# A change to a kernel

A Trainium2 kernel in Tile for eight cores. Each change is traced through the code before it is run; then its result is given, and at the end why.

## The inputs

From the reference program:

~~~python
D_MODEL = 1024
BATCH = 1
SEQ = 1024
DEPTH = 1
HEAD_DIM = 64
N_Q_HEADS = 8
N_KV_HEADS = 2
GROUP = N_Q_HEADS // N_KV_HEADS
WINDOW = 128
BLOCK = 128
ATTN_WIDTH = N_Q_HEADS * HEAD_DIM
KV_WIDTH = N_KV_HEADS * HEAD_DIM
CONV_WIDTH_CH = 512
CONV_TAPS = 3
MIX_WIDTH = ATTN_WIDTH + CONV_WIDTH_CH
IN_WIDTH = ATTN_WIDTH + 2 * KV_WIDTH + 3 * CONV_WIDTH_CH
D_FF = 2816
EPS = 1e-6
NEG_INF = -1e30
kernel_name = "hybrid_swa_sink_shortconv_convffn"
_drawn_inputs = setup_float32
def setup_float32(seed: int = 0) -> dict:
    key = jax.random.key(0)
    ks = jax.random.split(key, 16)
    f = jnp.float32
    L = DEPTH
    def gain(k, n):
        return jnp.ones((L, n), f) + 0.05 * jax.random.normal(k, (L, n), f)
    return {
        "x": jax.random.normal(ks[0], (BATCH, SEQ, D_MODEL), f),
        "attn_norm_w": gain(ks[1], D_MODEL),
        "w_in": jax.random.normal(ks[2], (L, D_MODEL, IN_WIDTH), f) * D_MODEL ** -0.5,
        "q_norm_w": gain(ks[3], HEAD_DIM),
        "k_norm_w": gain(ks[4], HEAD_DIM),
        "sinks": 0.5 * jax.random.normal(ks[5], (L, N_Q_HEADS), f),
        "conv_mix_w": jax.random.normal(ks[6], (L, CONV_TAPS, CONV_WIDTH_CH), f) * CONV_TAPS ** -0.5,
        "attn_out_norm_w": gain(ks[7], ATTN_WIDTH),
        "conv_out_norm_w": gain(ks[8], CONV_WIDTH_CH),
        "w_out": jax.random.normal(ks[9], (L, MIX_WIDTH, D_MODEL), f) * MIX_WIDTH ** -0.5,
        "ffn_norm_w": gain(ks[10], D_MODEL),
        "w_up": jax.random.normal(ks[11], (L, D_MODEL, 2 * D_FF), f) * D_MODEL ** -0.5,
        "ffn_conv_w": jax.random.normal(ks[12], (L, CONV_TAPS, 2 * D_FF), f) * CONV_TAPS ** -0.5,
        "w_down": jax.random.normal(ks[13], (L, D_FF, D_MODEL), f) * D_FF ** -0.5,
    }
def setup_float32(seed=0):
    import zlib
    import numpy as np
    out = dict(_drawn_inputs(seed))
    spreads = {}
    factors = {'sinks': 8.0}
    for name, (base, spread) in spreads.items():
        noise = np.random.default_rng([zlib.crc32(name.encode()), seed]).standard_normal(out[name].shape)
        drawn = base * np.exp(spread * noise) if base else spread * noise
        out[name] = __import__('jax').numpy.asarray(drawn.astype(out[name].dtype))
    for name, factor in factors.items():
        out[name] = (out[name] * factor).astype(out[name].dtype)
    return out
def setup_inputs():
    return {k: jnp.asarray(v).astype(jnp.bfloat16) for k, v in setup_float32(0).items()}
~~~

## The kernel

This version passes the check below.

~~~python
import numpy as np
import ml_dtypes
from concourse import bass, mybir
from concourse.libnrt import (
    PhysicalAddress,
    get_dma_mask_from_physical,
    logical_to_physical_core_id,
)
BF = mybir.dt.bfloat16
F32 = mybir.dt.float32
ALU = mybir.AluOpType
ACTF = mybir.ActivationFunctionType
AX = mybir.AxisListType
ET = mybir.EngineType
EPS = 1e-6
NEG = -1e30
def input_shard_spec():
    hb = "hbm"
    return {
        "sinks": (None, hb),
        "conv_mix_w": (None, None, hb),
        "attn_out_norm_w": (None, hb),
        "conv_out_norm_w": (None, hb),
        "w_down": (None, hb, None),
    }
C_MASK0, C_MASK1, C_COL = 128, 384, 640
def _tables():
    q = np.arange(128)[:, None]
    k = np.arange(256)[None, :]
    rel = q + 128 - k
    band = (rel >= 0) & (rel < 128)
    tab = np.zeros((4, 128, 642), np.float32)
    tab[:, :, 0:128] = np.eye(128)
    for s in range(4):
        tab[s, :, C_MASK0:C_MASK1] = np.where(band & ((k >= 128) | (s > 0)), 0.0, NEG)
        tab[s, :, C_MASK1:C_COL] = np.where(band, 0.0, NEG)
        tab[s, :, C_COL] = s > 0
    return tab.astype(ml_dtypes.bfloat16)
def _peer(arm, rank):
    base = arm.logical - arm.logical % 8
    phys = logical_to_physical_core_id(base + rank, 0, trn_type="TRN2")
    pa = PhysicalAddress.from_phys(phys)
    return pa, get_dma_mask_from_physical(arm.pa.phys, phys)
def kernel(tc, ins, outs):
    nc = tc.nc
    out = outs[0][0]
    x_d = ins["x"][0]
    win_d = ins["w_in"][0].rearrange("(kt p) f -> p kt f", p=128)
    wup_d = ins["w_up"][0].rearrange("(kt p) f -> p kt f", p=128)
    wdn_d = ins["w_down"][0].rearrange("(j p) f -> p j f", p=128)
    wout_d = ins["w_out"][0]
    tab_d = nc.inline_tensor(_tables(), name="const_tab")
    def rank_vals(eng):
        pid = eng.partition_id()
        h = pid % 2
        s = pid // 2
        return h, s
    sp_h, sp_s = rank_vals(nc.sync)
    gp_h, gp_s = rank_vals(nc.gpsimd)
    dv_h, dv_s = rank_vals(nc.vector)
    ac_h, ac_s = rank_vals(nc.scalar)
    from contextlib import ExitStack
    with ExitStack() as es:
        sb = es.enter_context(tc.sbuf_pool(name="sb", bufs=1))
        wk = es.enter_context(tc.sbuf_pool(name="wk", bufs=2))
        jk = es.enter_context(tc.sbuf_pool(name="jk", bufs=1))
        fw = es.enter_context(tc.sbuf_pool(name="fw", bufs=3))
        pbig = es.enter_context(tc.psum_pool(name="pbig", bufs=2))
        pone = es.enter_context(tc.psum_pool(name="pone", bufs=4))
        T = lambda shape, dt, name: sb.tile(shape, dt, name=name)
        ssr = [T([128, 8, 2], F32, f"ssr{t}") for t in range(2)]
        pr = [T([128, 1024], BF, f"pr{t}") for t in range(2)]
        hal = T([128, 8, 16], BF, "hal")
        dr = [T([128, 512], BF, f"dr{t}") for t in range(2)]
        gath = [T([128, 8, 512], BF, f"gath{t}") for t in range(2)]
        ctab = T([128, 642], BF, "ctab")
        ident = ctab[:, 0:128]
        mask = [ctab[:, C_MASK0:C_MASK1], ctab[:, C_MASK1:C_COL]]
        valid_t = T([128, 1], F32, "valid_t")
        ones = T([128, 1], BF, "ones")
        sinkb = T([128, 4], F32, "sinkb")
        prm = T([94, 128], BF, "prm")
        gA = T([128, 94], F32, "gA")
        gB = gA[:, 18:94]
        gqk = T([128, 1], F32, "gqk")
        x = [T([128, 1024], BF, f"x{t}") for t in range(3)]
        def load(eng, out_, in_):
            return eng.dma_start(out=out_, in_=in_)
        load(nc.scalar, ctab[:], tab_d[bass.ds(ac_s, 1), :, :].rearrange("a p f -> (a p) f"))
        load(nc.sync, x[1][:], x_d[bass.ds(sp_s * 256 + 128, 128), :])
        load(nc.scalar, x[0][:], x_d[bass.ds(ac_s * 256, 128), :])
        for i, nm in ((0, "attn_norm_w"), (8, "ffn_norm_w")):
            load(nc.gpsimd, prm[i : i + 8, :], ins[nm][0].rearrange("(k p) -> k p", p=128))
        for i, nm in ((16, "q_norm_w"), (17, "k_norm_w")):
            load(nc.gpsimd, prm[i : i + 1, :].rearrange("o (r d) -> o r d", r=2), ins[nm][0:1, :].unsqueeze(1).to_broadcast([1, 2, 64]))
        load(nc.gpsimd, prm[18:20, :], ins["attn_out_norm_w"][0].rearrange("(k p) -> k p", p=128))
        load(nc.gpsimd, prm[20:22, :], ins["conv_out_norm_w"][0].rearrange("(k p) -> k p", p=128))
        load(nc.gpsimd, prm[22:28, :], ins["conv_mix_w"][0].rearrange("t (k p) -> (t k) p", p=128))
        load(nc.gpsimd, sinkb[:], ins["sinks"][0].partition_broadcast(128))
        for a in range(2):
            for t3 in range(3):
                r0 = 28 + a * 33 + t3 * 11
                load(
                    nc.gpsimd,
                    prm[r0 : r0 + 11, :],
                    ins["ffn_conv_w"][0, t3, bass.ds(gp_h * 1408 + a * 2816, 1408)].rearrange("(j p) -> j p", p=128),
                )
        nc.gpsimd.memset(ones[:], 1.0)
        nc.vector.tensor_copy(valid_t[:], ctab[:, C_COL : C_COL + 1])
        valid = valid_t[:]
        wqkv = T([128, 8, 384], BF, "wqkv")
        wcv = T([128, 8, 768], BF, "wcv")
        wo = T([128, 4, 1024], BF, "wo")
        wup = [T([128, 8, 1408], BF, f"wup{a}") for a in range(2)]
        wdn = T([128, 11, 1024], BF, "wdn")
        nc.sync.dma_start(out=wqkv[:, :, 256:320], in_=win_d[:, :, bass.ds(sp_h * 64 + 512, 64)])
        nc.sync.dma_start(out=wqkv[:, :, 320:384], in_=win_d[:, :, bass.ds(sp_h * 64 + 640, 64)])
        nc.sync.dma_start(out=wqkv[:, :, 0:256], in_=win_d[:, :, bass.ds(sp_h * 256, 256)])
        nc.sync.dma_start(
            out=x[2][:],
            in_=x_d[bass.ds(((sp_s * 2 + 7) % 8) * 128, 128), :],
        )
        for i, c0 in enumerate((1280, 1792, 768)):
            nc.sync.dma_start(out=wcv[:, :, i * 256 : i * 256 + 256], in_=win_d[:, :, bass.ds(sp_h * 256 + c0, 256)])
        for i in range(2):
            nc.sync.dma_start(
                out=wo[:, i * 2 : i * 2 + 2, :],
                in_=wout_d[bass.ds(sp_h * 256 + i * 512, 256), :].rearrange("(k p) f -> p k f", p=128),
            )
        paced = []
        def paced_load(out_, in_):
            d = nc.sync.dma_start(out=out_, in_=in_)
            if len(paced) >= 3:
                tc.add_manual_dep(
                    d.ins,
                    paced[-3].ins.name,
                    mybir.DependencyInfo(mybir.DependencyClass.Sync, mybir.DependencyReason.DATA),
                    reason="bounded load backlog",
                )
            paced.append(d)
        for j0 in range(0, 11, 2):
            nj = min(2, 11 - j0)
            for a in range(2):
                paced_load(
                    wup[a][:, :, j0 * 128 : (j0 + nj) * 128],
                    wup_d[:, :, bass.ds(sp_h * 1408 + (a * 2816 + j0 * 128), nj * 128)],
                )
        for q in range(2):
            c0 = (1 - sp_h) * 512 if q == 0 else sp_h * 512
            for j0 in range(0, 11, 4):
                nj = min(4, 11 - j0)
                paced_load(wdn[:, j0 : j0 + nj, q * 512 : q * 512 + 512], wdn_d[:, j0 : j0 + nj, bass.ds(c0, 512)])
        pA = pone.tile([128, 94], BF, name="pA", tag="one")
        nc.tensor.transpose(pA[:], prm[:], ident[0:94, 0:94])
        nc.vector.tensor_copy(gA[:], pA[:])
        nc.vector.tensor_tensor(gqk[:], gA[:, 16:17], gA[:, 17:18], ALU.mult)
        hT = T([128, 8, 384], BF, "hT")
        kbd = T([128, 2, 384], BF, "kbd")
        vv = T([128, 3, 64], BF, "vv")
        nc.gpsimd.memset(kbd[:], 0.0)
        h2T = T([128, 8, 258], BF, "h2T")
        eps = T([128, 1], F32, "eps")
        nc.gpsimd.memset(eps[:], EPS)
        mhalf = T([128, 1], F32, "mhalf")
        nc.gpsimd.memset(mhalf[:], -0.5)
        def rsqrt_act(dst, src, scale):
            nc.scalar.activation(dst, src, ACTF.Ln, scale=scale, bias=eps[:])
            nc.scalar.activation(dst, dst, ACTF.Exp, scale=-0.5)
        def rsqrt_pool(dst, src, scale):
            nc.vector.tensor_scalar(dst, src, scale, EPS, ALU.mult, ALU.add)
            nc.gpsimd.tensor_tensor(dst, dst, mhalf[:], ALU.pow)
        def rows_to_T(xt, ss, rsqrt, gain, dstT, tok0, extra=None):
            r = wk.tile([128, 1], F32, name="r")
            rsqrt(r[:], ss[:], 1.0 / 1024)
            dg = wk.tile([128, 128], BF, name="dg")
            nc.vector.tensor_scalar(dg[:], ident, r[:], None, ALU.mult)
            if extra is not None:
                dg2 = wk.tile([128, 128], BF, name="dg2")
                nc.vector.tensor_scalar(dg2[:], dg[:], extra, None, ALU.mult)
                dg = dg2
            ps = pbig.tile([128, 8, 128], F32, name="psT", tag="big")
            for k in range(8):
                nc.tensor.matmul(ps[:, k, :], lhsT=xt[:, k * 128 : k * 128 + 128], rhs=dg[:], start=True, stop=True)
            nc.vector.tensor_tensor(
                dstT[:, 0:4, tok0 : tok0 + 128],
                ps[:, 0:4, :],
                gain[:, 0:4].unsqueeze(2).to_broadcast([128, 4, 128]),
                ALU.mult,
            )
            for k in range(4, 8):
                nc.scalar.activation(dstT[:, k, tok0 : tok0 + 128], ps[:, k, :], ACTF.Copy, scale=gain[:, k : k + 1])
        def stage_x(t):
            junk = jk.tile([128, 1024], BF, name="junk")
            ss = wk.tile([128, 1], F32, name="ss")
            nc.scalar.activation(junk[:], x[t][:], ACTF.Square, accum_out=ss[:])
            tok0 = (t + 1) * 128 if t < 2 else 0
            rows_to_T(x[t], ss, rsqrt_act, gA[:, 0:8], hT, tok0, extra=valid if t == 2 else None)
        qTs = [T([128, 2, 128], BF, f"qT{t}") for t in range(2)]
        def stage_qkv(t):
            blk = t + 1 if t < 2 else 0
            tok0 = blk * 128
            c0 = 0 if t < 2 else 256
            ps = pone.tile([128, 384], F32, name="psq", tag="one")
            for k in range(8):
                nc.tensor.matmul(
                    ps[:, c0:384], lhsT=hT[:, k, tok0 : tok0 + 128], rhs=wqkv[:, k, c0:384], start=(k == 0), stop=(k == 7)
                )
            nh = 5 if t < 2 else 1
            f0 = 0 if t < 2 else 256
            sq = wk.tile([128, 5, 64], F32, name="sq")
            nc.scalar.activation(sq[:, 0:nh, :], ps[:, f0:320].rearrange("p (a d) -> p a d", d=64), ACTF.Square)
            nc.scalar.activation(vv[:, blk, :], ps[:, 320:384], ACTF.Copy)
            s5 = wk.tile([128, 5], F32, name="s5")
            nc.vector.tensor_reduce(s5[:, 0:nh], sq[:, 0:nh, :], AX.X, ALU.add)
            r5 = wk.tile([128, 5], F32, name="r5")
            rsqrt_act(r5[:, 0:nh], s5[:, 0:nh], 1.0 / 64)
            qk = wk.tile([128, 6, 64], BF, name="qk")
            a0 = 0 if t < 2 else 4
            nc.vector.tensor_tensor(
                qk[:, a0:5, :],
                ps[:, f0:320].rearrange("p (a d) -> p a d", d=64),
                r5[:, 0:nh].unsqueeze(2).to_broadcast([128, nh, 64]),
                ALU.mult,
            )
            nc.scalar.activation(qk[:, 5, :], ps[:, 256:320], ACTF.Copy, scale=r5[:, nh - 1 : nh])
            pt = pone.tile([128, 3, 128], BF, name="pt", tag="one")
            for i in range(0 if t < 2 else 2, 3):
                nc.tensor.transpose(pt[:, i, :], qk[:, 2 * i : 2 * i + 2, :].rearrange("p a d -> p (a d)"), ident)
            for i in range(2):
                pp = slice(i * 64, i * 64 + 64)
                nc.vector.tensor_scalar(kbd[pp, i, tok0 : tok0 + 128], pt[pp, 2, :], gqk[pp, :], None, ALU.mult)
            if t < 2:
                nc.scalar.activation(qTs[t][:], pt[:, 0:2, :], ACTF.Copy)
        aT = [T([128, 2, 128], BF, f"aT{t}") for t in range(2)]
        ssl = [T([128, 2], F32, f"ssl{t}") for t in range(2)]
        def stage_att(t):
            k0 = t * 128
            S = pbig.tile([128, 4, 256], F32, name="S", tag="big")
            m4 = wk.tile([128, 4], F32, name="m4")
            nm = wk.tile([128, 4], F32, name="nm")
            l4 = wk.tile([128, 4], F32, name="l4")
            P = wk.tile([128, 4, 256], BF, name="P")
            for hp in range(2):
                hs = slice(2 * hp, 2 * hp + 2)
                nc.tensor.matmul(S[:, hs, :], lhsT=qTs[t][:, hp, :], rhs=kbd[:, :, k0 : k0 + 256], start=True, stop=False)
                nc.tensor.matmul(
                    S[:, hs, :], lhsT=ident, rhs=mask[t].unsqueeze(1).to_broadcast([128, 2, 256]), start=False, stop=True
                )
                nc.vector.tensor_reduce(m4[:, hs], S[:, hs, :], AX.X, ALU.max)
                nc.vector.scalar_tensor_tensor(nm[:, hs], m4[:, hs], -0.125, nsink[:, hs], ALU.mult, ALU.min)
                for hd in (2 * hp, 2 * hp + 1):
                    nc.scalar.activation(
                        P[:, hd, :], S[:, hd, :], ACTF.Exp, bias=nm[:, hd : hd + 1], scale=0.125, accum_out=l4[:, hd : hd + 1]
                    )
            e4 = wk.tile([128, 4], F32, name="e4")
            nc.vector.tensor_tensor(e4[:], sinkb[:], nm[:], ALU.add)
            nc.scalar.activation(e4[:], e4[:], ACTF.Exp)
            nc.vector.tensor_tensor(l4[:], l4[:], e4[:], ALU.add)
            rl = wk.tile([128, 4], F32, name="rl")
            nc.vector.reciprocal(rl[:], l4[:])
            pP = pone.tile([128, 4, 2, 128], BF, name="pP", tag="one")
            PT = wk.tile([128, 4, 2, 128], BF, name="PT")
            for hp in range(2):
                hs = slice(2 * hp, 2 * hp + 2)
                for hd in (2 * hp, 2 * hp + 1):
                    for j in range(2):
                        nc.tensor.transpose(pP[:, hd, j, :], P[:, hd, j * 128 : j * 128 + 128], ident)
            nc.vector.tensor_copy(PT[:, 0:2], pP[:, 0:2])
            nc.scalar.activation(PT[:, 2:4], pP[:, 2:4], ACTF.Copy)
            O = pone.tile([128, 4, 64], F32, name="O", tag="one")
            for hd in range(4):
                for j in range(2):
                    nc.tensor.matmul(O[:, hd, :], lhsT=PT[:, hd, j, :], rhs=vv[:, t + j, :], start=(j == 0), stop=(j == 1))
            a = wk.tile([128, 4, 64], BF, name="a")
            nc.vector.tensor_tensor(a[:], O[:], rl[:].unsqueeze(2).to_broadcast([128, 4, 64]), ALU.mult)
            junk = jk.tile([128, 256], BF, name="junk")
            nc.scalar.activation(
                junk[:], a[:].rearrange("p a d -> p (a d)"), ACTF.Square, accum_out=ssl[t][:, 0:1]
            )
            pa = pone.tile([128, 2, 128], BF, name="pa", tag="one")
            for i in range(2):
                nc.tensor.transpose(pa[:, i, :], a[:, 2 * i : 2 * i + 2, :].rearrange("p a d -> p (a d)"), ident)
            for i in range(2):
                nc.scalar.activation(aT[t][:, i, :], pa[:, i, :], ACTF.Copy, scale=gB[:, i : i + 1])
        cw = [T([128, 2, 128], BF, f"cw{t}") for t in range(2)]
        def stage_conv(t):
            tok0 = 128 + t * 128
            sqc = wk.tile([128, 2, 128], BF, name="sqc")
            for ct in range(2):
                ps = pone.tile([128, 3, 130], F32, name="psc", tag="one")
                for i in range(3):
                    lo = 2 if i == 2 else 0
                    for k in range(8):
                        nc.tensor.matmul(
                            ps[:, i, lo:130],
                            lhsT=wcv[:, k, i * 256 + ct * 128 : i * 256 + ct * 128 + 128],
                            rhs=hT[:, k, tok0 - 2 + lo : tok0 + 128],
                            start=(k == 0),
                            stop=(k == 7),
                        )
                z = wk.tile([128, 130], F32, name="z")
                zc = wk.tile([128, 130], F32, name="zc")
                nc.scalar.activation(zc[:], ps[:, 0, :], ACTF.Copy)
                nc.vector.tensor_tensor(z[:], zc[:], ps[:, 1, :], ALU.mult)
                y = wk.tile([128, 128], F32, name="y")
                w = lambda tap: gB[:, 4 + tap * 2 + ct : 5 + tap * 2 + ct]
                nc.scalar.activation(y[:], z[:, 2:130], ACTF.Copy, scale=w(2))
                nc.vector.scalar_tensor_tensor(y[:], z[:, 1:129], w(1), y[:], ALU.mult, ALU.add)
                nc.vector.scalar_tensor_tensor(y[:], z[:, 0:128], w(0), y[:], ALU.mult, ALU.add)
                c = wk.tile([128, 128], F32, name="c")
                nc.vector.tensor_tensor(c[:], y[:], ps[:, 2, 2:130], ALU.mult)
                nc.scalar.activation(sqc[:, ct, :], c[:], ACTF.Square)
                nc.scalar.activation(cw[t][:, ct, :], c[:], ACTF.Copy, scale=gB[:, 2 + ct : 3 + ct])
            psn = pone.tile([128, 1], F32, name="psn", tag="one")
            for ct in range(2):
                nc.tensor.matmul(psn[:], lhsT=sqc[:, ct, :], rhs=ones[:], start=(ct == 0), stop=(ct == 1))
            nc.vector.tensor_copy(ssl[t][:, 1:2], psn[:])
        Pb = [T([128, 1024], BF, f"Pb{t}") for t in range(2)]
        x1 = [T([128, 1024], BF, f"x1{t}") for t in range(2)]
        rr = [T([128, 2], F32, f"rr{t}") for t in range(2)]
        act = T([128, 11, 256], BF, "act")
        dsend = [T([128, 512], BF, f"dsend{t}") for t in range(2)]
        xr = [T([128, 512], F32, f"xr{t}") for t in range(2)]
        hsend = T([128, 8, 2], BF, "hsend")
        nsink = T([128, 4], F32, "nsink")
        nc.vector.tensor_scalar(nsink[:], sinkb[:], -1.0, None, ALU.mult)
        shared = [b[:] for b in (*ssr, *pr, hal, *dr, *gath)]
        cc = es.enter_context(tc.collective(replica_groups=[list(range(8))], shared_outs=shared, sems=10))
        (s_ss1, s_ss0, s_p1, s_p0, s_hal, s_d0, s_d1, s_f0, s_f1, s_f2) = cc.sems
        s_ss, s_p, s_d, s_f = (s_ss0, s_ss1), (s_p0, s_p1), (s_d0, s_d1), (s_f1, s_f0, s_f2)
        def to_pair(dst, src, sem):
            for arm in tc.SwitchCoreId([ET.Pool], n=128):
                pa, mask_ = _peer(arm, arm.logical % 8 ^ 1)
                cc.remote_dma(dst[:], src[:], remote_sem=sem, pid=pa.pnc, routing_id=pa.rid, dma_engine_mask=mask_)
            cc.wait_inc(sem, 16, acquire=[dst[:]])
        def to_all(dst, src, sem):
            n = cc.remote_dma_broadcast_einops(dst, src, remote_sem=sem, repeat="R p f -> S p R f")
            cc.wait_inc(sem, n, acquire=[dst])
        def stage_ss(t):
            to_all(ssr[t][:], ssl[t][:], s_ss[t])
            pair = [ssr[t][:, bass.ds(dv_s * 2 + i, 1), :].rearrange("p o f -> p (o f)") for i in range(2)]
            nc.vector.tensor_tensor(rr[t][:], pair[0], pair[1], ALU.add)
            rsqrt_act(rr[t][:], rr[t][:], 1.0 / 512)
        def stage_wout(t):
            psC = pbig.tile([128, 1024], F32, name="psC", tag="big")
            psA = pbig.tile([128, 1024], F32, name="psA", tag="big")
            for ps, lhs, w0 in ((psC, cw[t], 2), (psA, aT[t], 0)):
                for n in range(2):
                    for i in range(2):
                        nc.tensor.matmul(
                            ps[:, n * 512 : n * 512 + 512],
                            lhsT=lhs[:, i, :],
                            rhs=wo[:, w0 + i, n * 512 : n * 512 + 512],
                            start=(i == 0),
                            stop=(i == 1),
                        )
            for n in range(2):
                ns = slice(n * 512, n * 512 + 512)
                tmp = wk.tile([128, 512], F32, name="tmp")
                nc.scalar.activation(tmp[:], psC[:, ns], ACTF.Copy, scale=rr[t][:, 1:2])
                nc.vector.scalar_tensor_tensor(Pb[t][:, ns], psA[:, ns], rr[t][:, 0:1], tmp[:], ALU.mult, ALU.add)
        def stage_x1(t):
            to_pair(pr[t], Pb[t], s_p[t])
            nc.vector.tensor_tensor(x[t][:], x[t][:], Pb[t][:], ALU.add)
            ss2 = wk.tile([128, 2], F32, name="ss2")
            for n in range(2):
                ns = slice(n * 512, n * 512 + 512)
                nc.vector.tensor_tensor(x1[t][:, ns], x[t][:, ns], pr[t][:, ns], ALU.add)
                junk = jk.tile([128, 512], BF, name="junk")
                nc.scalar.activation(junk[:], x1[t][:, ns], ACTF.Square, accum_out=ss2[:, n : n + 1])
            ss = wk.tile([128, 1], F32, name="sss")
            nc.vector.tensor_tensor(ss[:], ss2[:, 0:1], ss2[:, 1:2], ALU.add)
            rows_to_T(x1[t], ss, rsqrt_pool, gA[:, 8:16], h2T, 2 + t * 128)
        def stage_halo():
            nc.vector.tensor_copy(hsend[:], h2T[:, :, 256:258])
            to_all(hal[:], hsend[:].rearrange("p a b -> p (a b)"), s_hal)
            nc.vector.tensor_scalar(
                h2T[:, :, 0:2],
                hal[:, bass.ds((dv_s * 2 + dv_h + 6) % 8, 1), :].rearrange("p o (a b) -> p (o a) b", b=2),
                valid,
                None,
                ALU.mult,
            )
        def gw(a, tap, j):
            c = 10 + a * 33 + tap * 11 + j
            return gB[:, c : c + 1]
        def stage_up(t):
            c0, n = (130, 128) if t == 1 else (0, 132)
            o0, m = (130, 126) if t == 1 else (0, 130)
            for j in range(11):
                ps = pone.tile([128, 2, 132], F32, name="psu", tag="one")
                for a in range(2):
                    for k in range(8):
                        nc.tensor.matmul(
                            ps[:, a, 0:n],
                            lhsT=wup[a][:, k, j * 128 : j * 128 + 128],
                            rhs=h2T[:, k, c0 : c0 + n],
                            start=(k == 0),
                            stop=(k == 7),
                        )
                tg = fw.tile([128, 2, 130], F32, name="tg")
                for a in range(2):
                    nc.scalar.activation(tg[:, a, 0:m], ps[:, a, 2 : 2 + m], ACTF.Copy, scale=gw(a, 2, j))
                    for tap in (1, 0):
                        nc.vector.scalar_tensor_tensor(
                            tg[:, a, 0:m], ps[:, a, tap : tap + m], gw(a, tap, j), tg[:, a, 0:m], ALU.mult, ALU.add
                        )
                sg = fw.tile([128, 130], F32, name="sg")
                nc.scalar.activation(sg[:, 0:m], tg[:, 0, 0:m], ACTF.Silu)
                eng = nc.vector if t == 1 else nc.gpsimd
                eng.tensor_tensor(act[:, j, o0 : o0 + m], sg[:, 0:m], tg[:, 1, 0:m], ALU.mult)
        def down_mm(ps, t, c0, n):
            for j in range(11):
                nc.tensor.matmul(
                    ps, lhsT=act[:, j, t * 128 : t * 128 + 128], rhs=wdn[:, j, c0 : c0 + n], start=(j == 0), stop=(j == 10)
                )
        def stage_down():
            for t in (1, 0):
                psP = pone.tile([128, 512], F32, name="psP", tag="one")
                down_mm(psP[:], t, 0, 512)
                nc.scalar.activation(dsend[t][:], psP[:], ACTF.Copy)
                to_pair(dr[t], dsend[t], s_d[t])
                nc.vector.tensor_tensor(xr[t][:], x1[t][:, bass.ds(dv_h * 512, 512)], dr[t][:], ALU.add)
            for t, c0, n in chunks:
                psO = pone.tile([128, 512], F32, name="psO", tag="one")
                down_mm(psO[:, 0:n], t, 512 + c0, n)
                nc.vector.tensor_tensor(gath[t][:, 0, c0 : c0 + n], psO[:, 0:n], xr[t][:, c0 : c0 + n], ALU.add)
            for arm in tc.SwitchCoreId([ET.Pool], n=128):
                me = arm.logical % 8
                if me:
                    pa, mask_ = _peer(arm, 0)
                    for i, (t, c0, n) in enumerate(chunks):
                        cc.remote_dma(
                            gath[t][:, me, c0 : c0 + n],
                            gath[t][:, 0, c0 : c0 + n],
                            remote_sem=s_f[i],
                            pid=pa.pnc,
                            routing_id=pa.rid,
                            dma_engine_mask=mask_,
                        )
                else:
                    for i, (t, c0, n) in enumerate(chunks):
                        inc = 0
                        for r in range(1, 8):
                            src = logical_to_physical_core_id(arm.logical + r, 0, trn_type="TRN2")
                            inc += bin(get_dma_mask_from_physical(src, arm.pa.phys)).count("1")
                        cc.wait_inc(s_f[i], inc, acquire=[gath[t][:, :, c0 : c0 + n]])
            ov = out.rearrange("(s t p) (hh c) -> t p s hh c", s=4, t=2, hh=2)
            for arm in tc.SwitchCoreId([ET.SP], n=128):
                if arm.logical % 8 == 0:
                    for t, c0, n in chunks:
                        for hh in range(2):
                            nc.sync.dma_start(
                                out=ov[t, :, :, hh, c0 : c0 + n],
                                in_=gath[t][:].rearrange("p (s h) c -> p s h c", h=2)[:, :, hh, c0 : c0 + n],
                            )
        chunks = ((1, 0, 512), (0, 0, 256), (0, 256, 256))
        stage_x(1)
        stage_x(0)
        stage_qkv(1)
        stage_qkv(0)
        stage_att(1)
        stage_conv(1)
        stage_x(2)
        stage_qkv(2)
        stage_ss(1)
        stage_wout(1)
        stage_att(0)
        stage_conv(0)
        stage_x1(1)
        stage_ss(0)
        stage_wout(0)
        stage_halo()
        stage_up(1)
        stage_x1(0)
        stage_up(0)
        stage_down()
~~~

## The check

Each version is built for the chip and then run in the instruction-level simulator with its race detector on. The run must end, and the outputs must be finite and agree with the reference within bounds. A version can fail by a data race, a semaphore race, a deadlock, NaN or inf, wrong values, a read of memory that it has not written, or a refusal by the build. The simulator fills memory that was never written with NaN and refuses most reads of bytes that still belong to an earlier tile. Tile gives a tile its slot at its first write; tiles of one tag take their slots in the order in which the code first writes them, while other ready work may be reordered; a deadlock over slots is found when the kernel is built.

## Change 1, to the kernel above

~~~diff
--- before.py
+++ after.py
@@ -79,32 +79,38 @@
         valid_t = T([128, 1], F32, "valid_t")
         ones = T([128, 1], BF, "ones")
         sinkb = T([128, 4], F32, "sinkb")
-        prm = T([94, 128], BF, "prm")
-        gA = T([128, 94], F32, "gA")
-        gB = gA[:, 18:94]
+        prmA = T([10, 128], BF, "prmA")
+        prmB = T([84, 128], BF, "prmB")
+        gA = T([128, 10], F32, "gA")
+        gB = T([128, 84], F32, "gB")
         gqk = T([128, 1], F32, "gqk")
         x = [T([128, 1024], BF, f"x{t}") for t in range(3)]
         def load(eng, out_, in_):
             return eng.dma_start(out=out_, in_=in_)
+        nc.scalar.preload_act_table_set("natural_log_exp_and_others")
         load(nc.scalar, ctab[:], tab_d[bass.ds(ac_s, 1), :, :].rearrange("a p f -> (a p) f"))
         load(nc.sync, x[1][:], x_d[bass.ds(sp_s * 256 + 128, 128), :])
         load(nc.scalar, x[0][:], x_d[bass.ds(ac_s * 256, 128), :])
-        for i, nm in ((0, "attn_norm_w"), (8, "ffn_norm_w")):
-            load(nc.gpsimd, prm[i : i + 8, :], ins[nm][0].rearrange("(k p) -> k p", p=128))
-        for i, nm in ((16, "q_norm_w"), (17, "k_norm_w")):
-            load(nc.gpsimd, prm[i : i + 1, :].rearrange("o (r d) -> o r d", r=2), ins[nm][0:1, :].unsqueeze(1).to_broadcast([1, 2, 64]))
-        load(nc.gpsimd, prm[18:20, :], ins["attn_out_norm_w"][0].rearrange("(k p) -> k p", p=128))
-        load(nc.gpsimd, prm[20:22, :], ins["conv_out_norm_w"][0].rearrange("(k p) -> k p", p=128))
-        load(nc.gpsimd, prm[22:28, :], ins["conv_mix_w"][0].rearrange("t (k p) -> (t k) p", p=128))
+        load(nc.gpsimd, prmA[0:8, :], ins["attn_norm_w"][0].rearrange("(k p) -> k p", p=128))
+        for i, nm in ((8, "q_norm_w"), (9, "k_norm_w")):
+            load(
+                nc.gpsimd,
+                prmA[i : i + 1, :].rearrange("o (r d) -> o r d", r=2),
+                ins[nm][0:1, :].unsqueeze(1).to_broadcast([1, 2, 64]),
+            )
+        load(nc.gpsimd, prmB[0:2, :], ins["attn_out_norm_w"][0].rearrange("(k p) -> k p", p=128))
+        load(nc.gpsimd, prmB[2:4, :], ins["conv_out_norm_w"][0].rearrange("(k p) -> k p", p=128))
+        load(nc.gpsimd, prmB[4:10, :], ins["conv_mix_w"][0].rearrange("t (k p) -> (t k) p", p=128))
         load(nc.gpsimd, sinkb[:], ins["sinks"][0].partition_broadcast(128))
         for a in range(2):
             for t3 in range(3):
-                r0 = 28 + a * 33 + t3 * 11
+                r0 = 10 + a * 33 + t3 * 11
                 load(
                     nc.gpsimd,
-                    prm[r0 : r0 + 11, :],
+                    prmB[r0 : r0 + 11, :],
                     ins["ffn_conv_w"][0, t3, bass.ds(gp_h * 1408 + a * 2816, 1408)].rearrange("(j p) -> j p", p=128),
                 )
+        load(nc.gpsimd, prmB[76:84, :], ins["ffn_norm_w"][0].rearrange("(k p) -> k p", p=128))
         nc.gpsimd.memset(ones[:], 1.0)
         nc.vector.tensor_copy(valid_t[:], ctab[:, C_COL : C_COL + 1])
         valid = valid_t[:]
@@ -113,20 +119,6 @@
         wo = T([128, 4, 1024], BF, "wo")
         wup = [T([128, 8, 1408], BF, f"wup{a}") for a in range(2)]
         wdn = T([128, 11, 1024], BF, "wdn")
-        nc.sync.dma_start(out=wqkv[:, :, 256:320], in_=win_d[:, :, bass.ds(sp_h * 64 + 512, 64)])
-        nc.sync.dma_start(out=wqkv[:, :, 320:384], in_=win_d[:, :, bass.ds(sp_h * 64 + 640, 64)])
-        nc.sync.dma_start(out=wqkv[:, :, 0:256], in_=win_d[:, :, bass.ds(sp_h * 256, 256)])
-        nc.sync.dma_start(
-            out=x[2][:],
-            in_=x_d[bass.ds(((sp_s * 2 + 7) % 8) * 128, 128), :],
-        )
-        for i, c0 in enumerate((1280, 1792, 768)):
-            nc.sync.dma_start(out=wcv[:, :, i * 256 : i * 256 + 256], in_=win_d[:, :, bass.ds(sp_h * 256 + c0, 256)])
-        for i in range(2):
-            nc.sync.dma_start(
-                out=wo[:, i * 2 : i * 2 + 2, :],
-                in_=wout_d[bass.ds(sp_h * 256 + i * 512, 256), :].rearrange("(k p) f -> p k f", p=128),
-            )
         paced = []
         def paced_load(out_, in_):
             d = nc.sync.dma_start(out=out_, in_=in_)
@@ -138,6 +130,20 @@
                     reason="bounded load backlog",
                 )
             paced.append(d)
+        paced_load(wqkv[:, :, 256:320], win_d[:, :, bass.ds(sp_h * 64 + 512, 64)])
+        paced_load(wqkv[:, :, 320:384], win_d[:, :, bass.ds(sp_h * 64 + 640, 64)])
+        paced_load(wqkv[:, :, 0:256], win_d[:, :, bass.ds(sp_h * 256, 256)])
+        paced_load(
+            x[2][:],
+            x_d[bass.ds(((sp_s * 2 + 7) % 8) * 128, 128), :],
+        )
+        for i, c0 in enumerate((1280, 1792, 768)):
+            paced_load(wcv[:, :, i * 256 : i * 256 + 256], win_d[:, :, bass.ds(sp_h * 256 + c0, 256)])
+        for i in range(2):
+            paced_load(
+                wo[:, i * 2 : i * 2 + 2, :],
+                wout_d[bass.ds(sp_h * 256 + i * 512, 256), :].rearrange("(k p) f -> p k f", p=128),
+            )
         for j0 in range(0, 11, 2):
             nj = min(2, 11 - j0)
             for a in range(2):
@@ -150,10 +156,10 @@
             for j0 in range(0, 11, 4):
                 nj = min(4, 11 - j0)
                 paced_load(wdn[:, j0 : j0 + nj, q * 512 : q * 512 + 512], wdn_d[:, j0 : j0 + nj, bass.ds(c0, 512)])
-        pA = pone.tile([128, 94], BF, name="pA", tag="one")
-        nc.tensor.transpose(pA[:], prm[:], ident[0:94, 0:94])
+        pA = pone.tile([128, 10], BF, name="pA", tag="one")
+        nc.tensor.transpose(pA[:], prmA[:], ident[0:10, 0:10])
         nc.vector.tensor_copy(gA[:], pA[:])
-        nc.vector.tensor_tensor(gqk[:], gA[:, 16:17], gA[:, 17:18], ALU.mult)
+        nc.vector.tensor_tensor(gqk[:], gA[:, 8:9], gA[:, 9:10], ALU.mult)
         hT = T([128, 8, 384], BF, "hT")
         kbd = T([128, 2, 384], BF, "kbd")
         vv = T([128, 3, 64], BF, "vv")
@@ -370,7 +376,7 @@
                 nc.scalar.activation(junk[:], x1[t][:, ns], ACTF.Square, accum_out=ss2[:, n : n + 1])
             ss = wk.tile([128, 1], F32, name="sss")
             nc.vector.tensor_tensor(ss[:], ss2[:, 0:1], ss2[:, 1:2], ALU.add)
-            rows_to_T(x1[t], ss, rsqrt_pool, gA[:, 8:16], h2T, 2 + t * 128)
+            rows_to_T(x1[t], ss, rsqrt_pool, gB[:, 76:84], h2T, 2 + t * 128)
         def stage_halo():
             nc.vector.tensor_copy(hsend[:], h2T[:, :, 256:258])
             to_all(hal[:], hsend[:].rearrange("p a b -> p (a b)"), s_hal)
@@ -459,6 +465,9 @@
         stage_x(0)
         stage_qkv(1)
         stage_qkv(0)
+        pB = pone.tile([128, 84], BF, name="pB", tag="one")
+        nc.tensor.transpose(pB[:], prmB[:], ident[0:84, 0:84])
+        nc.vector.tensor_copy(gB[:], pB[:])
         stage_att(1)
         stage_conv(1)
         stage_x(2)
@@ -471,6 +480,7 @@
         stage_ss(0)
         stage_wout(0)
         stage_halo()
+        nc.scalar.preload_act_table_set("silu_and_others")
         stage_up(1)
         stage_x1(0)
         stage_up(0)
~~~

### Trace

1. The diff in order.
   - Hunk 1a: `prm` [94,128] becomes `prmA` [10,128] and `prmB` [84,128]. `gA` shrinks to [128,10], and `gB` becomes its own [128,84] tile instead of a view of `gA`.
   - Hunk 1b: `nc.scalar.preload_act_table_set("natural_log_exp_and_others")` goes ahead of the scalar loads.
   - Hunk 1c: the gpsimd parameter loads are renumbered, and ffn_norm moves last, into rows 76:84.
   - Hunks 2 and 3: the nine `wqkv`, `x[2]`, `wcv` and `wo` loads move below `paced_load` and go through it.
   - Hunk 4: `pA` is [128,10], `ident[0:10, 0:10]`; `gqk` reads columns 8 and 9.
   - Hunk 5: `stage_x1` takes its gain from `gB[:, 76:84]`.
   - Hunk 6: `pB`, tag "one", is transposed and copied to `gB` after `stage_qkv(0)`.
   - Hunk 7: a `silu_and_others` preload goes before `stage_up(1)`.

2. Are all rows of the two parameter tiles written before the transposes read them whole? `prmA[0:8]`, then row 8, then row 9: ten rows of ten. `prmB`: 0:2, 2:4, 4:10. For the taps, `r0 = 10 + a * 33 + t3 * 11` gives 10, 21, 32 for a=0 and 43, 54, 65 for a=1, so the last ends at 76. Then 76:84 holds ffn_norm. That is 84 of 84, with no overlap. Fourteen gpsimd parameter loads stood before (2+2+3+1+6), and fourteen stand now (1+2+3+1+6+1).

3. Do the column readers still match? Old `gB` began at old column 18, which was attn_out_norm. New `prmB` row 0 is attn_out_norm too.
   - `stage_att` uses `gB[:, i : i + 1]`, columns 0 and 1: attn_out_norm.
   - `stage_conv` uses 2+ct for conv_out_norm and `4 + tap * 2 + ct`, columns 4 to 9, for conv_mix, whose row order is (t k).
   - `gw` uses `10 + a * 33 + tap * 11 + j`. First 10, a middle one (a=1, tap=0, j=5) is 48, in the block starting at 43, and the last is 10+33+22+10=75.
   - `gB[:, 76:84]` has eight columns, ffn_norm by k, and `rows_to_T` indexes `gain[:, 0:4]` and 4 to 7 within them.
   - `gA[:, 0:8]` stays attn_norm. `gqk` multiplies columns 8 and 9, q_norm and k_norm, each loaded twice across 128 entries.

   The mapping is exact.

4. Does anything read `gB` before its write in program order? The copy `nc.vector.tensor_copy(gB[:], pB[:])` follows `stage_qkv(0)`. Calls ahead of it are `stage_x(1)`, `stage_x(0)`, `stage_qkv(1)`, `stage_qkv(0)`; these read `gA[:, 0:8]` and `gqk` only. The first `gB` read is the `aT` scale at the end of `stage_att(1)`, issued after the copy, so a tracked RAW dependency orders it on ScalarE. `stage_x(2)` and `stage_qkv(2)` come later but use `gA` and `gqk`. The lambdas and `gw` close over the name `gB`, which is bound to the tile before any call. No stale name `prm` remains in the printed diff.

5. Are the two transposes legal? `pB` is [128,84] bf16: 168 bytes, within one 2 KiB bank. The input has 84 partitions and the identity is `ident[0:84, 0:84]`, both starting at partition 0. The Trainium skill's PSUM page says a transpose of 2-byte elements writes pairs as 4-byte words and that an odd count damages the half-word after the last; 84 and 10 are even with unit step, so every pair is an aligned word. The evacuation reads PSUM as bf16 and writes an fp32 SBUF tile on VectorE, which may read any dtype there. That transpose clears the written-bits of its own bank; two live tiles do not share a bank, so no open accumulation group is harmed.

6. Could `pB` block the four "one" slots? The order of first writes becomes pA, psq(1), pt(1), psq(0), pt(0), pB, then pP, O, pa of `stage_att(1)`. `pB` takes the slot released by psq(1) at the latest: after pA, psq(1), pt(1), psq(0) fill four slots, pt(0) reuses pA's and pB reuses psq(1)'s. The readers of psq(1), namely `sq`, `vv`, `qk`, need only `hT`, `wqkv` and `s5`, none of which needs `gB`. `pB` itself waits on the `prmB` loads and `ctab`, which depend on no compute. Its one reader is the vector copy, which then frees it. No cycle is formed.

7. Can the paced loads deadlock or lose an edge? The first three (three `wqkv` pieces) have `len(paced)` 0, 1, 2 and get no edge. The fourth, `x[2]`, waits on `paced[-3]`, the first. The middle load `wo[:, 0:2]`, index 7, waits on index 4. The chain continues into `wup` and `wdn`: 9 + 12 + 6 = 27 loads, the last, index 26, waiting on index 23. Every edge points backwards. The destinations are fresh bufs=1 tiles, so no load waits on compute, and the first trip does not depend on the `x[1]` load. Adding edges removes no data edge: readers of `wqkv`, `wcv`, `wo` and `x[2]` still follow these writes in code. The first `wcv` or `wqkv` use comes in stages at the bottom of the file. Slices and offsets are copied unchanged, so column 256 still gets K, 320 V and 0 Q.

8. Could a preloaded table leave a function evaluated on the wrong set? The skill's ScalarE page says a function missing from the active set gives wrong values silently, but that a back-end pass puts a load before every activation that needs one. The first set has Ln and Exp; Copy and Square are cheap functions listed among fillers or the 1-ulp group. After the Silu preload, `stage_x1(0)` uses Square, Copy and `rsqrt_pool`, whose power runs on GpSimd, so it needs no Ln. Exp and Ln work in `stage_att(0)` and `stage_ss(0)` precedes that preload in code. If the scheduler shifted the preload, the cost would be another load. The printed lines do not show how the builder handles the call or resolves the name `silu_and_others`; that stays unseen.

9. Space: `prmA` plus `prmB` add one 256-byte row of padding-scale growth; `gA` plus `gB` total 40+336=376 bytes, equal to the old `gA`. Growth is a few hundred bytes. Semaphores, shared buffers and collective waits are untouched.

10. Weighing: no fault was found. The riskiest new access is the read of `gB` by later stages, closed by `nc.vector.tensor_copy(gB[:], pB[:])` standing before `stage_att(1)`, with all 84 rows of `prmB` loaded. The residual doubt is the builder's treatment of the two table preloads. The forecast is a pass.

Verdict before the run: it passes the check (chance of passing: 90 in 100).

### Result

The version passed the check.

## Why change 1 passed

A near version read memory that it had not written, or went out of bounds:

~~~text
concourse.bass_interp.WorkerFailure: Worker process crashed during simulation: 1 (exit code 1), 2 (exit code 1), 3 (exit code 1), 4 (exit code 1), 5 (exit code 1), 6 (exit code 1), 7 (exit code 1), 8 (exit code 1)
Worker 1 raised ValueError: prmB_134: access pattern [[1408, 3], [1, 1408]] at element offset 1280, with 2-byte elements, spans bytes [0, 2816) of each partition, counted from the tensor's first byte there, but the tensor's bytes there are [0, 256). On trn2 a run past the end does not wrap into the next partition: it lands on whatever is allocated after the tensor in the same one. Keep the access inside the tensor, or allocate one tensor that covers the whole range
[cut]
~~~

From that version to this one:

~~~diff
--- before.py
+++ after.py
@@ -104,9 +104,11 @@
         load(nc.gpsimd, sinkb[:], ins["sinks"][0].partition_broadcast(128))
         for a in range(2):
-            load(
-                nc.gpsimd,
-                prmB[10 + a * 33 : 43 + a * 33, :].rearrange("(t j) p -> t j p", t=3),
-                ins["ffn_conv_w"][0, :, bass.ds(gp_h * 1408 + a * 2816, 1408)].rearrange("t (j p) -> t j p", p=128),
-            )
+            for t3 in range(3):
+                r0 = 10 + a * 33 + t3 * 11
+                load(
+                    nc.gpsimd,
+                    prmB[r0 : r0 + 11, :],
+                    ins["ffn_conv_w"][0, t3, bass.ds(gp_h * 1408 + a * 2816, 1408)].rearrange("(j p) -> j p", p=128),
+                )
         load(nc.gpsimd, prmB[76:84, :], ins["ffn_norm_w"][0].rearrange("(k p) -> k p", p=128))
         nc.gpsimd.memset(ones[:], 1.0)
~~~

The change splits one parameter tile in two, so every row of `prmA` and `prmB` must be filled before the two transposes read them whole, and every `gB` column must keep its meaning. The riskiest part is the 66 rows of conv taps, 10 to 75 of `prmB`. The line that keeps them right is `r0 = 10 + a * 33 + t3 * 11` with the destination `prmB[r0 : r0 + 11, :]`. Each of the six loads steps partitions in dim 0 only and stays, in each partition, inside that partition's 256-byte row, and `gw` reads the same columns, 10 to 75.

The near version wrote the same 33 rows in one DMA per half, through `prmB[10 + a * 33 : 43 + a * 33, :].rearrange("(t j) p -> t j p", t=3)`. There dim 0 counts taps and steps 11 rows, 11 × 128 = 1408 elements, while `j` steps whole rows in a later dim. The message shows that pattern with `j` and `p` joined into one run of 1408 elements: `[[1408, 3], [1, 1408]]` at offset 1280 (row 10), spanning 2816 bytes where the tensor has 256. The rule comes from the message and from the Trainium skill's DMA page: the partition is taken from dim 0 alone, and later steps run on inside that partition's row. Splitting by `t3` removes the later partition step.

`gB` is filled by `nc.vector.tensor_copy(gB[:], pB[:])` ahead of `stage_att(1)`, its first reader.

On a chip. No chip run of this version is shown, and a pass in the simulator leaves that open.

The trace in hindsight. The forecast was right. Steps 2 and 3 decided it: 84 of 84 rows written, columns matched. Step 2 counted coverage without checking the shape of each destination's access pattern, which is where the near version broke.

Step 7 holds: `paced.append(d)` comes after the test, so the first three loads get no edge and the fourth waits on the first. The totals 9 + 12 + 6 = 27 also hold. 

Step 8 left the builder's handling of `preload_act_table_set` open; the pass settles that it accepts both names.

To carry over. When a parameter tile is split or its row loads are merged, check for each DMA that the SBUF side steps partitions in dim 0 only, besides checking that all rows are covered and that column readers follow the new numbering.
